# A change to a kernel

A Trainium2 kernel in Tile. Each change is traced through the code before it is run; then its result is given, and at the end why.

## The inputs

From the reference program:

~~~python
D_MODEL = 1024
BATCH = 1
SEQ = 2048
DEPTH = 1
D_MIX = D_MODEL
D_A = D_MIX // 4
D_B = D_MIX // 4
D_C = D_MIX // 2
A_HEADS = 4
A_HEAD_DIM = D_A // A_HEADS
SGU_CHUNK = 128
CONV_WIDTH = 31
C_HEADS = 4
C_HEAD_DIM = D_C // C_HEADS
HGRN_CHUNK = 64
LN_EPS = 1e-5
DEEPNORM_ALPHA = (2 * DEPTH) ** 0.25
DEEPNORM_BETA = (8 * DEPTH) ** -0.25
SPLIT_SIZES = (D_A, D_A, D_A, D_B, D_B, D_B, D_C, D_C, D_C, D_C)
D_IN = 3 * D_A + 3 * D_B + 4 * D_C
_first_inputs = first_inputs
_narrow_inputs = first_inputs
D_MIX_2 = D_MODEL
POOL_WINDOWS = (2, 4, 8, 16)
N_POOL_GROUPS = len(POOL_WINDOWS)
POOL_WIDTH = D_MIX_2 // 4
POOL_GROUP = POOL_WIDTH // N_POOL_GROUPS
DIFF_WIDTH = D_MIX_2 // 2
DIFF_HEAD_DIM = 64
DIFF_HEADS = DIFF_WIDTH // (2 * DIFF_HEAD_DIM)
SB_WIDTH = D_MIX_2 - POOL_WIDTH - DIFF_WIDTH
SB_HEAD_DIM = 64
SB_HEADS = SB_WIDTH // SB_HEAD_DIM
D_IN_2 = POOL_WIDTH + 3 * DIFF_WIDTH + 3 * SB_WIDTH
D_FF = -(-(8 * D_MODEL) // (3 * 256)) * 256
Q_BLOCK = 128
def setup_inputs(seed=0):
    out = dict(first_inputs(seed))
    for name, value in second_inputs(seed + 1).items():
        if name != "x":
            out[name + "_2"] = value
    return out
def setup_inputs(seed=0):
    import zlib
    import numpy as np
    out = dict(_drawn_inputs(seed))
    spreads = {}
    factors = {'lam_q2_2': 64.0, 'lam_k2_2': 64.0}
    for name, (base, spread) in spreads.items():
        noise = np.random.default_rng([zlib.crc32(name.encode()), seed]).standard_normal(out[name].shape)
        drawn = base * np.exp(spread * noise) if base else spread * noise
        out[name] = __import__('jax').numpy.asarray(drawn.astype(out[name].dtype))
    for name, factor in factors.items():
        out[name] = (out[name] * factor).astype(out[name].dtype)
    return out
~~~

## The kernel

This version passes the check below. Parts that the changes do not touch are left out, as marked.

~~~python
from contextlib import ExitStack
import numpy as np
import concourse.bass as bass
import concourse.tile as tile
from concourse import mybir
F32 = mybir.dt.float32
F16 = mybir.dt.float16
BF16 = mybir.dt.bfloat16
U8 = mybir.dt.uint8
AF = mybir.ActivationFunctionType
ALU = mybir.AluOpType
AX = mybir.AxisListType
PSUM = bass.MemoryType.PSUM
DRAM = bass.MemoryType.DRAM
S = 2048
D = 1024
KD = D // 128
NB = S // 512
# ... lines 19 to 23 left out
CONV = 31
HALO = 32
PIECE = 1024
CONV_AHEAD = (0, 2, 4)
LO_POOL = 4
# ... lines 29 to 36 left out
PON = 2
EN = 10
UN = 11
LAST_B = 2
UNITS = (0, 2, 3, 1, 4, 5)
MIX_ROWS = (0, 2)
FF = 2816
NFF = FF // 128
# ... lines 45 to 55 stand in the diff
for _name, _w in (
    ("conv_w", 2 * CONV), ("conv_b", 2), ("conv_g", 2), ("conv_bb", 2), ("lb", 4), ("hg", 4),
    ("sgu_b", 4), ("pscale", 2), ("dg", 1), ("sg", 1),
):
    COLS[_name] = (_n, _n + _w)
    _n += _w
NCOLS = _n
class Kernel:
    def __init__(self, tc, a, out, ctx):
        self.tc, self.nc, self.a, self.out, self.ctx = tc, tc.nc, a, out, ctx
    def pool(self, name, bufs=1, space=None, ctx=None):
        kw = {"space": space} if space is not None else {}
        return (ctx or self.ctx).enter_context(self.tc.tile_pool(name=name, bufs=bufs, **kw))
    def banks(self, name, sizes, ctx):
        pools = [self.pool(f"{name}{j}", n, PSUM, ctx=ctx) for j, n in enumerate(sizes)]
        turns = [p for p, n in zip(pools, sizes) for _ in range(n)]
        def tile():
            turns.append(turns.pop(0))
            return turns[-1].tile([128, 512], F32, tag="pq", name="pq")
        return tile
    def col(self, name, i=0):
        s, _ = COLS[name]
        return self.cols[:, s + i:s + i + 1]
    def setup(self):
        nc, a = self.nc, self.a
        self.const = const = self.pool("const")
        self.tp = self.pool("T", 4)
        self.wp = self.pool("W", 5)
        self.ws = self.pool("WS", 2)
        self.dram = self.pool("dram", 1, DRAM)
# ... lines 86 to 97 left out
    def bcast(self, pool, src, n, tag):
        t = pool.tile([128, n], F32, tag=tag, name=tag)
        self.nc.scalar.dma_start(t, src.rearrange("(o n) -> o n", o=1).to_broadcast([128, n]))
        return t
    def split_w(self, st, shape, pool=None):
        nc = self.nc
        w = (pool or self.wp).tile([128, 2] + shape[1:], F16, tag="w", name="w")
        h, lo = w[:, 0], w[:, 1]
        nc.scalar.copy(h, st)
        nc.gpsimd.tensor_tensor(lo, st, h, ALU.subtract)
        return h, lo
    def weight(self, src, pool=None):
        st = self.ws.tile([128, KD, 128], F32, tag="ws", name="ws")
        self.nc.sync.dma_start(st, src)
        return self.split_w(st, [128, KD, 128], pool)
    def row_weight(self, src, k, pool=None):
        st = self.ws.tile([128, D], F32, tag="ws", name="ws")
        self.nc.sync.dma_start(st, src[k * 128:(k + 1) * 128, :])
        return self.split_w(st, [128, D], pool)
    def gemm_ct(self, w, b, pool=None):
        nc = self.nc
        wh, wl = w
        th, tl = self.T[b]
        ps = (pool or self.pg).tile([128, 512], F32, tag="pg", name="pg")
# ... lines 122 to 130 left out
            st = self.ws.tile([128, KD, 128], F32, tag="ws", name="ws")
# ... lines 132 to 135 left out
    def gemm_tc2(self, w, b, i0):
        nc = self.nc
        wh, wl = [w[:, p].rearrange("p k j c -> p k (j c)") for p in range(2)]
        th, tl = self.T[b]
        ps = self.pg.tile([128, 2, 256], F32, tag="pg", name="pg")
# ... lines 141 to 147 left out
    def load_x(self, b, tiles):
        nc = self.nc
        th = self.tp.tile([128, KD, 512], F16, tag="th", name="th")
        tl = self.tp.tile([128, KD, 512], F16, tag="tl", name="tl")
# ... lines 152 to 162 left out
    def y_scratch(self, name):
        return [
            [self.dram.tile([128, KD, 512], F16, name=f"{name}{b}{p}") for p in "hl"] for b in range(NB)
        ]
    def store(self, yd, k, b, src, scale=None):
# ... lines 168 to 178 left out
    def block1(self):
        self.y1d = self.y_scratch("y1d")
        with ExitStack() as cw:
# ... lines 182 to 198 left out
                return lambda: pool.tile(sh, F32, tag=tag, name="xs")
            tiles = [
# ... lines 201 to 219 left out
    def consts1(self):
# ... lines 221 to 223 left out
        self.A = [self.ma.tile([128, 4, 128], F32, name=f"A{x}") for x in range(2)]
# ... lines 225 to 247 left out
    def hgrn_unit(self, h, b, w):
        nc = self.nc
        wq, wg, wf, wv = w
# ... lines 251 to 270 left out
        ps = self.gemm_ct(wv, b)
# ... lines 272 to 293 left out
        A = self.A[(h * NB + b) % 2]
        L = self.m2.tile([128, 4, 32], F32, tag="L", name="L")
        for i, B in enumerate(STEPS):
# ... lines 297 to 304 left out
            M = 64 if i == 2 else 32
            m, wd = M // (4 * B), x0 + 2 * B
# ... lines 307 to 318 left out
            if i < 2:
                spots = [(slice(0, 128), L)]
            else:
                for j in range(0, 128, 32):
                    nc.scalar.copy(A[j:j + 32, :, j:j + 32], L[j:j + 32])
                spots = [(slice(j, j + 64), A[:, :, j:j + 64]) for j in (0, 64)]
# ... lines 325 to 337 left out
            for j, t in enumerate((q[:, :, 0:B], q[:, :, B:2 * B], g2[:, :, 0], g3)):
                to, by = nx[..., j * B:(j + 1) * B], tv[:, :, 0]
# ... lines 340 to 348 left out
        ps = self.lv.tile([128, 512], F32, tag="lv", name="lv")
# ... lines 350 to 361 left out
        ps = self.pt.tile([128, 4, 128], F32, tag="pt", name="pt")
# ... lines 363 to 368 left out
        for c in range(4):
            first = self.state is None
# ... lines 371 to 387 left out
        ps = self.pt.tile([128, 4, 128], F32, tag="pt", name="pt")
# ... lines 389 to 395 left out
    def conv(self):
        nc = self.nc
        pairs = [self.weight_pair(self.a["w1"], j, self.wc) for j in range(0, 6, 2)]
# ... lines 399 to 402 left out
        for b in range(NB):
# ... lines 404 to 415 left out
            for ct in range(2):
                for j in range(CONV):
                    wcol = self.cols[:, cw0 + ct * CONV + j:cw0 + ct * CONV + j + 1]
                    src = h[:, ct, HALO - (CONV - 1) + j:HALO - (CONV - 1) + j + 512]
# ... lines 420 to 498 left out
    def out_phase(self, cw, blk):
        nc, a = self.nc, self.a
        yp = self.pool(f"oy{blk}", 2, ctx=cw)
        wx = self.pool(f"oW{blk}", 3, ctx=cw)
        row = self.pool(f"orow{blk}", 1, ctx=cw)
        m = self.pool(f"om{blk}", 2, ctx=cw)
        xp = self.pool(f"ox{blk}", 2 - blk, ctx=cw)
        sm = self.pool(f"osm{blk}", 4, ctx=cw)
        pq = self.banks(f"opq{blk}", OPQ, cw)
        w = [self.row_weight(a[("wo1", "wo2")[blk]], k, None if k < 5 else wx) for k in range(KD)]
        gr = self.bcast(row, a[("n1", "n2")[blk]], D, "gr")
        if blk == 0:
            pg = self.bcast(row, a["post_ln_g"], D, "pg")
            pb = self.bcast(row, a["post_ln_b"], D, "pb")
# ... lines 513 to 517 left out
        for b in range(NT // 2):
            y = []
            for p in range(2):
                t = yp.tile([128, KD, 256], F16, tag=f"y{p}", name="y")
                nc.sync.dma_start(t, yd[b // 2][p][:, :, (b % 2) * 256:(b % 2 + 1) * 256])
                y.append(t)
            yh, yl = y
            for c in range(2):
                t = b * 2 + c
                cs, ts = slice(c * 128, (c + 1) * 128), slice(t * 128, (t + 1) * 128)
                if blk == 0:
                    r = m.tile([128, D], F32, tag="r", name="r")
                    nc.scalar.dma_start(r, a["x"][ts, :])
                    st = sm.tile([128, 2, 6], F32, tag="bst", name="bst")
                else:
                    r = self.x2p[len(self.x2)].tile([128, D], F32, tag="x2", name="x2")
                    nc.scalar.dma_start(r, self.x1d[t])
                    self.x2.append(r)
                for n in range(2):
                    ns = slice(n * 512, (n + 1) * 512)
                    ps = pq()
                    for k in range(KD):
                        wh, wl = w[k]
                        nc.tensor.matmul(ps, yh[:, k, cs], wh[:, ns], start=k == 0, stop=False)
                        nc.tensor.matmul(ps, yh[:, k, cs], wl[:, ns], start=False, stop=False)
                        nc.tensor.matmul(ps, yl[:, k, cs], wh[:, ns], start=False, stop=k == KD - 1)
                    if blk == 0:
                        nc.vector.scalar_tensor_tensor(r[:, ns], r[:, ns], ALPHA, ps, ALU.mult, ALU.add)
                        nc.vector.bn_stats(st[:, n], r[:, ns])
                    else:
                        nc.vector.tensor_tensor(r[:, ns], r[:, ns], ps, ALU.add)
                x = r
                if blk == 0:
                    mv = sm.tile([128, 2], F32, tag="mv", name="mv")
                    nc.vector.bn_aggr(mv, st)
                    rs = sm.tile([128, 1], F32, tag="rs", name="rs")
                    self.rstd(rs, mv[:, 1:2], self.eps_ln)
                    nc.vector.tensor_scalar(x, r, mv[:, 0:1], rs, ALU.subtract, ALU.mult)
                    nc.vector.tensor_tensor(x, x, pg, ALU.mult)
                    nc.gpsimd.tensor_tensor(x, x, pb, ALU.add)
                    nc.scalar.dma_start(self.x1d[t], x)
                if t % 4 == 0:
                    newT.append((
                        self.tp.tile([128, KD, 512], F16, tag="th", name="th"),
                        self.tp.tile([128, KD, 512], F16, tag="tl", name="tl"),
                    ))
                xn = xp.tile([128, D], F32, tag="xn", name="xn")
                ss = sm.tile([128, 1], F32, tag="ss", name="ss")
                nc.scalar.activation(xn, x, AF.Square, accum_out=ss)
                self.rstd(ss, ss, self.eps_rms, 1.0 / D)
                nc.vector.scalar_tensor_tensor(xn, x, ss, gr, ALU.mult, ALU.mult)
                hl = m.tile([128, 2, D], F16, tag="hl", name="hl")
                nc.scalar.copy(hl[:, 0], xn)
                nc.vector.tensor_tensor(hl[:, 1], xn, hl[:, 0], ALU.subtract)
                s = slice(t % 4 * 128, (t % 4 + 1) * 128)
                for p in range(2):
                    nc.sync.dma_start_transpose(newT[-1][p][:, :, s], hl[:, p])
# ... lines 575 to 611 stand in the diff
                    ps = pq()
                    for k in range(KD):
                        wh, wl = w[k]
                        nc.tensor.matmul(ps, yh[:, k, cs], wh[:, ns], start=k == 0, stop=False)
# ... lines 616 to 625 stand in the diff
                nc.scalar.activation(xf, r, AF.Square, accum_out=ss)
# ... lines 627 to 665 stand in the diff
            self.ep = self.pool("E", EN, ctx=c2)
            self.up = self.pool("U", UN, ctx=c2)
            self.m = self.pool("am", 2, ctx=c2)
            self.yp = self.pool("ayp", 1, ctx=c2)
            self.one = self.pool("aone", 1, ctx=c2)
            self.sm = self.pool("asm", 4, ctx=c2)
            self.pg = self.pool("pg", PGN, PSUM, ctx=c2)
            self.sc = self.pool("sc", SCN, PSUM, ctx=c2)
            self.po = self.pool("apo", PON, PSUM, ctx=c2)
# ... lines 675 to 678 left out
            self.turn = self.turn2 = 0
            self.later = []
            for u, (kind, k, *w) in enumerate(units):
# ... lines 682 to 685 left out
                for b in range(NB):
                    self.last_rows = self.last_unit and b >= LAST_B
                    while done < min(NB, b + 1 + (LAST_AHEAD if self.last_unit else AHEAD)):
                        gemm(done)
                        done += 1
                    for c, _ in enumerate((self.diff if kind == "diff" else self.stick)(ops, k, b)):
                        if c in MIX_ROWS:
                            next(mix, None)
                        self.later = [(n - 1, f) for n, f in self.later]
                        while self.later and self.later[0][0] <= 0:
                            self.later.pop(0)[1]()
# ... lines 697 to 709 stand in the diff
        self.turn2 += 1
        if self.last_unit and not self.last_rows and self.turn2 % 5 == 2:
            return self.pg.tile([128, 512], F32, tag="pg", name="sc")
        return self.sc.tile([128, 512], F32, tag="sc", name="sc")
    def consts2(self):
        nc, a, const = self.nc, self.a, self.const
        st = self.m.tile([128, 3, 128], F32, tag="o4", name="cst")
        nc.scalar.dma_start(st, a["bias"])
# ... lines 718 to 727 left out
        for j, n in enumerate(("lam_q1", "lam_k1", "lam_q2", "lam_k2")):
            nc.scalar.dma_start(lq[:, j], a[n].rearrange("(o n) -> o n", o=1).to_broadcast([128, 64]))
        d = self.lamd
        for j in range(2):
            nc.vector.tensor_tensor(lq[:, 2 * j], lq[:, 2 * j], lq[:, 2 * j + 1], ALU.mult)
            nc.vector.tensor_reduce(d[:, j:j + 1], lq[:, 2 * j], AX.X, ALU.add)
        nc.scalar.activation(d, d, AF.Exp)
        nc.vector.tensor_tensor(self.nlam, d[:, 0:1], d[:, 1:2], ALU.subtract)
        nc.vector.tensor_scalar(self.nlam, self.nlam, LAM_INIT, -1.0, ALU.add, ALU.mult)
        nc.vector.tensor_scalar(self.dg, self.col("dg"), 1.0 - LAM_INIT, None, ALU.mult)
    def unit_gemm(self, cols):
        nc = self.nc
        wk, wq, wv = [self.weight(self.a["w2"][cols[c]]) for c in (1, 0, 2)]
        ks = [self.up.tile([128, S], F16, tag="u", name=f"k{r}") for r in range(2)]
        vs = [self.up.tile([128, NT // 2, 2, 128], F16, tag="u", name="v") for _ in range(2)]
        qs = []
        def gemm(b):
            bs = slice(b * 512, (b + 1) * 512)
            ps = self.gemm_ct(wk, b)
            kh = self.one.tile([128, 512], F16, tag="kh", name="kh")
            kl = self.one.tile([128, 512], F16, tag="kl", name="kl")
            nc.scalar.copy(kh, ps)
            nc.vector.tensor_tensor(kl, ps, kh, ALU.subtract)
            for r in range(2):
                rs = slice(r * 64, (r + 1) * 64)
# ... lines 753 to 755 left out
            vt = self.one.tile([128, 2, 512], F16, tag="vt", name="vt")
            nc.scalar.copy(vt[:, 0], ps)
            nc.vector.tensor_tensor(vt[:, 1], ps, vt[:, 0], ALU.subtract)
# ... lines 759 to 761 left out
            qq = self.up.tile([128, 2, 2, 512], F16, tag="u", name="q")
            qn = self.one.tile([128, 2, 512], F16, tag="qn", name="qn")
# ... lines 764 to 770 left out
    def scores(self, ops, r, i, strict):
        nc = self.nc
        qs, ks, _ = ops
        q = qs[i // 4][:, r, :, i % 4 * 128:(i % 4 + 1) * 128]
        W = (i + 1) * 128
        out = []
        for p in range(0, W, 512):
# ... lines 778 to 780 left out
            last = p + n == W
# ... lines 782 to 789 left out
    def parts(self, A, free, n, eng):
# ... lines 791 to 800 left out
            e = self.tp.tile([128, 2, PIECE], F32, tag=("th", "tl")[self.turn % 2], name="e")
# ... lines 802 to 813 left out
    def finish(self, o4, k, b, g):
        nc = self.nc
        ps = self.po.tile([128, 4, 128], F32, tag="po", name="pt")
        for c in range(4):
            nc.tensor.transpose(ps[:, c], o4[:, c], self.ident)
        self.store(self.y2d, k, b, ps.rearrange("p c t -> p (c t)"), g)
    def diff(self, ops, k, b):
        nc = self.nc
        o8 = self.m.tile([128, 4, 2, 128], F32, tag="o4", name="o8")
        s4 = self.sm.tile([128, 4], F32, tag="s4", name="s4")
        for c in range(4):
            po = self.po.tile([128, 2, 128], F32, tag="po", name="po")
            i = b * 4 + c
            W = (i + 1) * 128
            E = [(self.etiles(n), n) for n in (min(PIECE, W - p) for p in range(0, W, PIECE))]
            ss = self.sm.tile([128, 2, 4], F32, tag="ss", name="ss")
            for r in range(2):
# ... lines 831 to 838 left out
                for x, (e, n) in enumerate(E):
                    nc.scalar.activation(
                        e[r][:, 0:n], e[r][:, 0:n], AF.Exp, bias=nm[:, len(sc) - 1:len(sc)], scale=-1.0,
                        accum_out=ss[:, r, x:x + 1]
                    )
            m = len(E)
            sums = ss[:, :, 0]
            if m > 1:
                sums = self.sm.tile([128, 2], F32, tag="sums", name="sums")
# ... lines 848 to 853 left out
            for x, ((e1, e2), n) in enumerate(E):
                nc.vector.scalar_tensor_tensor(e1[:, 0:n], e2[:, 0:n], cf, e1[:, 0:n], ALU.mult, ALU.add)
                eng = nc.gpsimd if (i + x) % 4 < LO_POOL else nc.vector
# ... lines 857 to 870 left out
    def head_norm(self, o, d):
        nc = self.nc
        n = 128 // d
        ss = self.sm.tile([128, 4 * n], F32, tag=f"hn{n}", name="hn")
# ... lines 875 to 882 left out
        sv = ss.rearrange("p (c h) -> p c h", h=n).unsqueeze(3).to_broadcast([128, 4, n, d])
        nc.vector.tensor_tensor(ov, ov, sv, ALU.mult)
    def stick(self, ops, k, b):
        nc = self.nc
        o8 = self.m.tile([128, 4, 2, 128], F32, tag="o4", name="o8")
        for c in range(4):
            po = self.po.tile([128, 2, 128], F32, tag="po", name="po")
            i = b * 4 + c
            W = (i + 1) * 128
            for r in range(2):
                sc = self.scores(ops, r, i, True)
                pieces, carry = [], None
                for p0 in reversed(range(0, W, PIECE)):
                    n = min(PIECE, W - p0)
                    g, A = self.etiles(n)
# ... lines 898 to 905 left out
                    nc.vector.tensor_tensor_scan(
                        rev, rev, self.zero.to_broadcast([128, n + 1]), 1.0, ALU.mult, ALU.add
                    )
                    if p0:
                        carry = self.sm.tile([128, 1], F32, tag="carry", name="carry")
                        nc.vector.tensor_copy(carry, g[:, 0:1])
                    nc.gpsimd.tensor_tensor(A[:, 0:n], g[:, 1:n + 1], g[:, 0:n], ALU.subtract)
                    pieces.append((self.parts(A, g, n, nc.vector), p0 // 128, n // 128))
                self.spread(pieces, ops, slice(r * 64, (r + 1) * 64), po[:, :, r * 64:(r + 1) * 64])
# ... lines 915 to 917 left out
        def done():
            self.head_norm(o4, 64)
            self.finish(o4, k, b, self.col("sg"))
        self.later.append((LAST_DELAY if self.last_unit else DELAY, done))
    def pool_mixer(self, ct):
        nc = self.nc
        P, n = 16, 512
        last = self.one.tile([128, P], F32, tag="tail", name="last")
        w = self.weight(self.a["w2"][ct])
        nc.gpsimd.memset(last, 0.0)
        for b in range(NB):
            u = self.one.tile([128, P + n], F32, tag="qn", name="u")
            nc.gpsimd.tensor_copy(u[:, 0:P], last)
            nc.scalar.copy(u[:, P:P + n], self.gemm_ct(w, b))
            nc.gpsimd.tensor_copy(last, u[:, n:n + P])
            cur, prev, W = u, None, 1
            for x in range(2 + 2 * ct):
                dst = self.one.tile([128, P + n], F32, tag=f"m{x % 2}", name="win")
                nc.gpsimd.tensor_tensor(
                    dst[:, 2 * W - 1:P + n], cur[:, 2 * W - 1:P + n], cur[:, W - 1:P + n - W], ALU.add
                )
                cur, prev, W = dst, cur, 2 * W
            for src, h in ((prev, slice(0, 64)), (cur, slice(64, 128))):
                o = P
                if b == 0:
                    first = slice(P, 2 * P)
                    nc.vector.tensor_tensor(cur[h, first], src[h, first], self.invcnt[h, ct, 0:P], ALU.mult)
                    nc.vector.tensor_tensor(cur[h, first], cur[h, first], u[h, first], ALU.subtract)
                    o = 2 * P
                rest = slice(o, P + n)
                nc.vector.scalar_tensor_tensor(
                    cur[h, rest], src[h, rest], self.invcnt[h, ct, P:P + 1], u[h, rest], ALU.mult, ALU.subtract
                )
            ps = self.pg.tile([128, 512], F32, tag="pg", name="pm")
# ... lines 952 to 1151 stand in the diff
    x = f["x"][0]
    a["x"] = np.ascontiguousarray(x)
    a["xT"] = np.ascontiguousarray(x.T).reshape(KD, 128, S)
    def tiles(w, cols):
        return np.stack([w[:, c:c + 128].reshape(KD, 128, 128).transpose(1, 0, 2) for c in cols])
    order = [768, 1024, 896, 1152, 1280, 1408]
    for h in range(4):
        order += [1536 + 128 * h, 3072 + 128 * h, 2048 + 128 * h, 2560 + 128 * h]
    order += [128 * j for j in range(6)]
    a["w1"] = tiles(f["w_in"][0], order)
# ... lines 1162 to 1165 left out
    a["n1"], a["n2"] = f["norm1_g_2"][0], f["norm2_g_2"][0]
# ... lines 1167 to 1181 left out
    a["w2"] = tiles(f["w_in_2"][0], range(0, 2560, 128))
    a["wo2"] = f["w_out_2"][0]
    a["wg"] = tiles(f["w_gate_2"][0], range(0, FF, 128))
    a["wu"] = tiles(f["w_up_2"][0], range(0, FF, 128))
    a["wd"] = f["w_down_2"][0]
# ... lines 1187 to 1189 left out
    a["final_g"] = f["final_norm_g_2"]
# ... lines 1191 to 1194 left out
    for i, B in enumerate(STEPS):
        M = 64 if i == 2 else 32
# ... lines 1197 to 1199 left out
    masks.append(s % 32 == np.arange(32))
# ... lines 1201 to 1230 left out
~~~

## The check

Each version is built for the chip and then run in the instruction-level simulator with its race detector on. The run must end, and the outputs must be finite and agree with the reference within bounds. A version can fail by a data race, a semaphore race, a deadlock, NaN or inf, wrong values, a read of memory that it has not written, or a refusal by the build. The simulator fills memory that was never written with NaN and refuses most reads of bytes that still belong to an earlier tile. Tile gives a tile its slot at its first write; tiles of one tag take their slots in the order in which the code first writes them, while other ready work may be reordered; a deadlock over slots is found when the kernel is built.

## Change 1, to the kernel above

~~~diff
--- before.py
+++ after.py
@@ -45,11 +45,9 @@
 STEPS = (1, 4, 16)
 OPQ = (2, 2, 2)
 UPQ = (2, 4)
-X2 = (1, 7)
+CHUNKS = (3, 3, 3, 2)
 MASKS = ((0, 24, 40), (48, 72, 88), (96, 144, 176))
 NMASK = 224
-GROUPS = (slice(0, 2), slice(2, 4), slice(4, 6), slice(6, 7))
-MIDS = 1
 QS = (0, 1, 6, 3, 4, 5, 2)
 COLS = {}
 _n = 0
@@ -575,37 +573,35 @@
         self.T = newT
     def out2(self, cw):
         nc, a = self.nc, self.a
-        xp = self.pool("ux", 3, ctx=cw)
+        gen = self.pool("gen", 8, ctx=cw)
+        xp = self.pool("ux", 2, ctx=cw)
         sp = self.pool("us", 1, ctx=cw)
-        one = self.pool("uo", 1, ctx=cw)
+        hp = self.pool("uh", 6, ctx=cw)
         m = self.pool("um", 2, ctx=cw)
         sm = self.pool("usm", 4, ctx=cw)
         pq = self.banks("upq", UPQ, cw)
-        w = [self.row_weight(a["wo2"], k, None if k < 5 else self.gen) for k in range(KD)]
-        self.x2 = []
-        self.x2d = [self.dram.tile([128, D], F32, name=f"x2d{t}") for t in range(8)]
-        self.t7d = [self.dram.tile([128, 7, 4, 512], F16, name=f"t7d{p}") for p in "hl"]
+        w = [self.row_weight(a["wo2"], k, None if k < 5 else gen) for k in range(KD)]
+        self.x2d = [self.dram.tile([128, 2, D], F32, name=f"x2d{t}") for t in range(8)]
+        slots = [(self.x7, "x7")] * 6 + [(self.tp, "th")] * 4 + [(self.tp, "tl")] * 4
         self.T7 = [
-            [self.tp.tile([128, 4, 2, 512] if j < 3 else [128, 2, 4, 512], F16, tag=tag, name=tag) for j in range(4)]
-            for tag in ("th", "tl")
+            [pool.tile([128, 4, 2, 512], F16, tag=tag, name=tag) for pool, tag in slots[7 * h:7 * h + 7]]
+            for h in range(2)
         ]
-        spare, gr = [self.T7[p][3][:, 1].rearrange("p t n -> p (t n)").bitcast(F32) for p in range(2)]
-        spare = spare.rearrange("p (x n) -> p x n", x=2)
-        nc.scalar.dma_start(gr, a["n2"].rearrange("(o n) -> o n", o=1).to_broadcast([128, D]))
+        gr = self.bcast(self.ws, a["n2"], D, "ws")
         for u in range(4 * NB // 2):
             half, tp = u // 4, u % 4
             if tp % 2 == 0:
                 ys = []
                 for q in range(2):
                     for p in range(2):
-                        t = self.gen.tile([128, KD, 256], F16, tag="w", name="y")
+                        t = gen.tile([128, KD, 256], F16, tag="w", name="y")
                         nc.sync.dma_start(t, self.y2d[2 * half + q][p][:, :, tp * 128:tp * 128 + 256])
                         ys.append(t)
             xs = []
             cs = slice(tp % 2 * 128, tp % 2 * 128 + 128)
             for q in range(2):
                 yh, yl = ys[2 * q:2 * q + 2]
-                r = (m if half else self.x2p[len(self.x2)]).tile([128, D], F32, tag="x2", name="x2")
+                r = m.tile([128, D], F32, tag="x2", name="x2")
                 nc.sync.dma_start(r, self.x1d[8 * half + 4 * q + tp])
                 for n in range(2):
                     ns = slice(n * 512, (n + 1) * 512)
@@ -616,10 +612,7 @@
                         nc.tensor.matmul(ps, yh[:, k, cs], wl[:, ns], start=False, stop=False)
                         nc.tensor.matmul(ps, yl[:, k, cs], wh[:, ns], start=False, stop=k == KD - 1)
                     nc.vector.tensor_tensor(r[:, ns], r[:, ns], ps, ALU.add)
-                if half:
-                    nc.sync.dma_start(self.x2d[4 * q + tp], r)
-                else:
-                    self.x2.append(r)
+                nc.sync.dma_start(self.x2d[u][:, q], r)
                 xn = xp.tile([128, 2, 512], F32, tag="xn", name="xn")
                 xf = xn.rearrange("p h n -> p (h n)")
                 ss = sm.tile([128, 1], F32, tag="ss", name="ss")
@@ -627,39 +620,32 @@
                 self.rstd(ss, ss, self.eps_rms, 1.0 / D)
                 nc.vector.scalar_tensor_tensor(xf, r, ss, gr, ALU.mult, ALU.mult)
                 xs.append(xn)
-            s4 = sp.tile([128, 1, 512], F32, tag="s4", name="s4")
-            self.seven(xs[0], xs[1], spare[:, 0], spare[:, 1], s4[:, 0], nc.vector)
-            hl = [m.tile([128, 7, 512], F16, tag="hl", name="hl") for _ in range(2)]
-            self.seven_parts(
-                (xs[0], xs[1], spare, s4), [hl[0][:, s] for s in GROUPS], [hl[1][:, s] for s in GROUPS], nc.vector
-            )
-            if half == 0:
+            s3 = sp.tile([128, 3, 512], F32, tag="s3", name="s3")
+            self.seven(xs[0], xs[1], *[s3[:, j] for j in range(3)], nc.vector)
+            for j, src in enumerate((xs[0], xs[1], s3[:, 0:2], s3[:, 2:3])):
+                n = src.shape[1]
+                hl = [hp.tile([128, 2, 512], F16, tag="hl", name="hl")[:, 0:n] for _ in range(2)]
+                nc.scalar.copy(hl[0], src)
+                nc.vector.tensor_tensor(hl[1], src, hl[0], ALU.subtract)
                 for p in range(2):
-                    for j in range(4):
-                        n = min(2, 7 - 2 * j)
-                        to = self.T7[p][j][:, tp] if n == 2 else self.T7[p][j][:, 0:1, tp]
+                    i = 7 * p + 2 * j
+                    if n == 2 and i % 2 == 0:
+                        spots = [(self.T7[half][i // 2][:, tp], hl[p])]
+                    else:
+                        spots = [
+                            (self.T7[half][(i + x) // 2][:, tp, (i + x) % 2:(i + x) % 2 + 1], hl[p][:, x:x + 1])
+                            for x in range(n)
+                        ]
+                    for to, of in spots:
                         nc.sync.dma_start_transpose(
-                            to.rearrange("p x (k t) -> p (x k) t", t=128),
-                            hl[p][:, 2 * j:2 * j + n].rearrange("p x n -> p (x n)"),
+                            to.rearrange("p x (k t) -> p (x k) t", t=128), of.rearrange("p x n -> p (x n)")
                         )
-            else:
-                for p in range(2):
-                    tt = one.tile([128, 7, 512], F16, tag="tt", name="tt")
-                    nc.sync.dma_start_transpose(
-                        tt.rearrange("p q (k t) -> p (q k) t", t=128), hl[p].rearrange("p q n -> p (q n)")
-                    )
-                    nc.sync.dma_start(self.t7d[p][:, :, tp], tt)
-        self.x2 = [self.x2[2 * (t % 4) + t // 4] for t in range(8)]
     def seven(self, r1, r2, s1, s2, s4, eng=None):
         eng = eng or self.nc.gpsimd
         eng.tensor_tensor(s1, r2[:, 0], r2[:, 1], ALU.add)
         eng.tensor_tensor(r2[:, 0], r1[:, 0], r2[:, 0], ALU.subtract)
         eng.tensor_tensor(s2, s1, r1[:, 0], ALU.subtract)
         eng.tensor_tensor(s4, r1[:, 1], s2, ALU.subtract)
-    def seven_parts(self, srcs, his, los, eng):
-        for src, h, lo in zip(srcs, his, los):
-            self.nc.scalar.copy(h, src)
-            eng.tensor_tensor(lo, src, h, ALU.subtract)
     def block2(self):
         self.y2d = self.y_scratch("y2d")
         with ExitStack() as c2:
@@ -697,13 +683,10 @@
             for _, f in self.later:
                 f()
         with ExitStack() as c3:
-            self.gen = self.pool("gen", 9, ctx=c3)
-            x2p = [self.pool(f"x2{j}", n, ctx=c3) for j, n in enumerate(X2)]
-            self.x2p = [p for p, n in zip(x2p, X2) for _ in range(n)]
+            self.x7 = self.pool("x7", 6, ctx=c3)
             with ExitStack() as cw:
                 self.out2(cw)
-            with ExitStack() as cw:
-                self.ffn(cw)
+            self.ffn()
     def etile(self):
         return self.ep.tile([128, PIECE + 8], F32, tag="e", name="e")
     def score_tile(self):
@@ -952,200 +935,199 @@
             nc.tensor.matmul(ps, self.poolw[:, ct], cur[:, P:P + n], start=True, stop=True)
             self.store(self.y2d, ct, b, ps, self.col("pscale", ct))
             yield
-    def part(self, p, q):
-        t = self.T7[p][q // 2]
-        return t[:, :, q % 2] if q < 6 else t[:, 0]
-    def ffn(self, cw):
+    def part(self, half, p, q):
+        i = 7 * p + q
+        return self.T7[half][i // 2][:, :, i % 2]
+    def ffn(self):
+        self.md = [
+            [self.dram.tile([128, 4, 14, 128], F16, name=f"md{f}{h}") for h in range(2)] for f in range(NFF // 2)
+        ]
+        with ExitStack() as cw:
+            pc = self.pool("pc2", 3, PSUM, ctx=cw)
+            pb = self.pool("pb", 3, PSUM, ctx=cw)
+            pa = self.pool("pa", 2, PSUM, ctx=cw)
+            self.psums = ((pa, "pa"), (pb, "pb"), (pc, "pc"))
+            with ExitStack() as c1:
+                self.ffn_in(c1)
+            with ExitStack() as c1:
+                self.ffn_out(c1)
+    def seven_weights(self, b1, b2, inner, wt, pools, eng):
+        nc = self.nc
+        r1, r2 = [self.ws.tile([128, 2, 512], F32, tag="ws", name="ws") for _ in range(2)]
+        nc.sync.dma_start(r1, b1)
+        nc.sync.dma_start(r2, b2)
+        t = wt.tile([128, 3, 512], F32, tag="wt", name="wt")
+        if inner:
+            b11, b21, b12, b22, swap = r1[:, 0], r1[:, 1], r2[:, 0], r2[:, 1], 0
+        else:
+            b11, b12, b21, b22, swap = r1[:, 0], r1[:, 1], r2[:, 0], r2[:, 1], 1
+        nc.gpsimd.tensor_tensor(b12, b12, b11, ALU.subtract)
+        nc.gpsimd.tensor_tensor(t[:, 0], b22, b12, ALU.subtract)
+        nc.gpsimd.tensor_tensor(t[:, 1], t[:, 0], b11, ALU.subtract)
+        nc.gpsimd.tensor_tensor(t[:, 2], b21, t[:, 0], ALU.subtract)
+        g = []
+        for src, (h, lo) in zip((r1, r2, t), pools):
+            nc.scalar.copy(h, src)
+            eng.tensor_tensor(lo, src, h, ALU.subtract)
+            g.append([(h[:, j], lo[:, j]) for j in range(src.shape[1])])
+        (w11, x), (y, w22), (t2, t3, t4) = g
+        w21, t1 = (y, x) if swap else (x, y)
+        return w11, w21, w22, t4, t1, t2, t3
+    def tiles3(self):
+        return [pool.tile([128, 512], F32, tag=tag, name=tag) for pool, tag in self.psums]
+    def ffn_in(self, cw):
         nc, a = self.nc, self.a
+        wx = [self.pool(f"fW{j}", 1, ctx=cw) for j in range(2)]
         wt = self.pool("fwt", 1, ctx=cw)
-        wx = [self.pool("fW0", 1, ctx=cw)]
-        s1p = self.pool("fs1", 1, ctx=cw)
-        wx.append(self.pool("fW1", 1, ctx=cw))
-        ms = self.pool("fms", 1, ctx=cw)
-        wd = self.pool("fwd", 1, ctx=cw)
-        mp = self.pool("mid", MIDS, ctx=cw)
-        hp = self.pool("fh", 1, ctx=cw)
-        sm = self.pool("fsm", 4, ctx=cw)
-        pc = self.pool("pc2", 3, PSUM, ctx=cw)
-        pb = self.pool("pb", 3, PSUM, ctx=cw)
-        pa_ = self.pool("pa", 2, PSUM, ctx=cw)
-        self.turn, self.turn3 = 0, 1
-        spare = [self.T7[p][3][:, 1].rearrange("p t n -> p (t n)").bitcast(F32) for p in range(2)]
-        fg = self.bcast(self.gen, a["final_g"], D, "w")
-        def weights(parts, pools, eng):
-            b1, b2, inner = parts
-            self.turn3 += 1
-            pool, tag = ((self.ws, "ws"), (self.gen, "w"))[self.turn3 % 2]
-            r1, r2 = [pool.tile([128, 2, 512], F32, tag=tag, name="ws") for _ in range(2)]
-            nc.sync.dma_start(r1, b1)
-            nc.sync.dma_start(r2, b2)
-            t = wt.tile([128, 3, 512], F32, tag="wt", name="wt")
-            if inner:
-                b11, b21, b12, b22, swap = r1[:, 0], r1[:, 1], r2[:, 0], r2[:, 1], 0
-            else:
-                b11, b12, b21, b22, swap = r1[:, 0], r1[:, 1], r2[:, 0], r2[:, 1], 1
-            nc.gpsimd.tensor_tensor(b12, b12, b11, ALU.subtract)
-            nc.gpsimd.tensor_tensor(t[:, 0], b22, b12, ALU.subtract)
-            nc.gpsimd.tensor_tensor(t[:, 1], t[:, 0], b11, ALU.subtract)
-            nc.gpsimd.tensor_tensor(t[:, 2], b21, t[:, 0], ALU.subtract)
-            g = []
-            for src, (pool, tag), n in zip((r1, r2, t), pools, (2, 2, 3)):
-                w = pool.tile([128, 2, n, 512], F16, tag=tag, name="w7")
-                nc.scalar.copy(w[:, 0], src)
-                eng.tensor_tensor(w[:, 1], src, w[:, 0], ALU.subtract)
-                g.append([(w[:, 0, j], w[:, 1, j]) for j in range(n)])
-            (w11, x), (y, w22), (t2, t3, t4) = g
-            w21, t1 = (y, x) if swap else (x, y)
-            return w11, w21, w22, t4, t1, t2, t3
-        gu = [[(self.wp, "w"), (self.wp, "w"), (x, "wc")] for x in wx]
-        dn = [(self.gen, "w"), (self.gen, "w"), (wd, "dc")]
-        def tiles():
-            return [
-                pool.tile([128, 512], F32, tag=tag, name=tag)
-                for pool, tag in ((pa_, "pa"), (pb, "pb"), (pc, "pc"))
-            ]
-        def proj(w, first):
-            A = [self.part(p, q).rearrange("p t (k s) -> p t k s", s=128) for q in QS for p in range(2)]
-            pa, pb_, pc_ = tiles()
+        sp = self.pool("fs", 1, ctx=cw)
+        hp = self.pool("fh", 4, ctx=cw)
+        mp = self.pool("mid", 1, ctx=cw)
+        def weights(src, f, j, eng):
+            ws = [(self.wp, "w", 2), (self.wp, "w", 2), (wx[j], "wc", 3)]
+            ws = [pool.tile([128, 2, n, 512], F16, tag=tag, name="w7") for pool, tag, n in ws]
+            return self.seven_weights(src[f], src[f + 1], True, wt, [(w[:, 0], w[:, 1]) for w in ws], eng)
+        def proj(w, half, h, first):
+            pa, pb, pc = self.tiles3()
             def prod(i, ps, start):
                 wh, wl = [t.rearrange("p (k c) -> p k c", c=128) for t in w[i - 1]]
-                ah, al = A[2 * (i - 1):2 * i]
+                ah, al = [
+                    self.part(half, p, QS[i - 1]).rearrange("p t (k s) -> p t k s", s=128) for p in range(2)
+                ]
                 for k in range(4):
                     nc.tensor.matmul(ps, wh[:, k], ah[:, :, k], start=start and k == 0, stop=False, skip_group_check=True)
                     nc.tensor.matmul(ps, wh[:, k], al[:, :, k], start=False, stop=False, skip_group_check=True)
                     nc.tensor.matmul(ps, wl[:, k], ah[:, :, k], start=False, stop=k == 3, skip_group_check=True)
-            self.turn += 1
-            s1 = s1p.tile([128, 512], F32, tag="s1", name="s1")
-            if self.turn == 1:
-                u = self.gen.tile([128, 2, 512], F32, tag="w", name="u")
-                u2, u3 = u[:, 0], u[:, 1]
-            else:
-                u2, u3 = [sp[:, self.turn % 2 * 512:self.turn % 2 * 512 + 512] for sp in spare]
+            def emit(j, src):
+                dst = h[j // 2][:, j % 2]
+                if first:
+                    nc.scalar.activation(dst, src, AF.Silu)
+                else:
+                    nc.vector.tensor_tensor(dst, dst, src, ALU.mult)
+            s1 = sp.tile([128, 512], F32, tag="s1", name="s1")
+            u = sp.tile([128, 2, 512], F32, tag="u", name="u")
+            u2, u3 = u[:, 0], u[:, 1]
             prod(1, pa, True)
             nc.scalar.copy(s1, pa)
-            prod(6, pb_, True)
-            nc.vector.tensor_tensor(u2, s1, pb_, ALU.add)
-            prod(5, pc_, True)
+            prod(6, pb, True)
+            nc.vector.tensor_tensor(u2, s1, pb, ALU.add)
+            prod(5, pc, True)
             prod(2, pa, False)
-            self.emit(first, 0, pa)
-            prod(7, pb_, False)
-            nc.vector.tensor_tensor(u3, s1, pb_, ALU.add)
-            nc.vector.tensor_tensor(u3, u3, pc_, ALU.add)
-            self.emit(first, 3, u3)
-            prod(4, pb_, False)
-            nc.vector.tensor_tensor(s1, s1, pb_, ALU.add)
-            self.emit(first, 2, s1)
-            prod(3, pc_, False)
-            nc.vector.tensor_tensor(u2, u2, pc_, ALU.add)
-            self.emit(first, 1, u2)
-        def down(pairs, tp, end=False):
-            ts = slice(tp * 128, (tp + 1) * 128)
-            x1, x2 = self.x2[tp], self.x2[4 + tp]
+            emit(0, pa)
+            prod(7, pb, False)
+            nc.vector.tensor_tensor(u3, s1, pb, ALU.add)
+            nc.vector.tensor_tensor(u3, u3, pc, ALU.add)
+            emit(3, u3)
+            prod(4, pb, False)
+            nc.vector.tensor_tensor(s1, s1, pb, ALU.add)
+            emit(2, s1)
+            prod(3, pc, False)
+            nc.vector.tensor_tensor(u2, u2, pc, ALU.add)
+            emit(1, u2)
+        wg = weights(a["wg"], 0, 0, nc.vector)
+        for f in range(0, NFF, 2):
+            wu = weights(a["wu"], f, 1, nc.vector)
+            for half in range(2):
+                h = [hp.tile([128, 2, 512], F32, tag="h", name="h") for _ in range(2)]
+                proj(wg, half, h, True)
+                if half and f + 2 < NFF:
+                    wg = weights(a["wg"], f + 2, 0, nc.gpsimd)
+                proj(wu, half, h, False)
+                s3 = sp.tile([128, 3, 512], F32, tag="s3", name="s3")
+                self.seven(h[0], h[1], *[s3[:, j] for j in range(3)], nc.vector)
+                for j, src in enumerate((h[0], h[1], s3)):
+                    n = src.shape[1]
+                    mid = mp.tile([128, 4, n, 2, 128], F16, tag=f"mid{j}", name="mid")
+                    to = mid.rearrange("p t x l c -> p x l t c")
+                    for x in range(n):
+                        sv = src[:, x].rearrange("p (t c) -> p t c", c=128)
+                        nc.scalar.copy(to[:, x, 0], sv)
+                        nc.vector.tensor_tensor(to[:, x, 1], sv, to[:, x, 0], ALU.subtract)
+                    nc.sync.dma_start(
+                        self.md[f // 2][half][:, :, 4 * j:4 * j + 2 * n], mid.rearrange("p t x l c -> p t (x l) c")
+                    )
+    def ffn_out(self, cw):
+        nc, a = self.nc, self.a
+        wd = [self.pool(f"wd{j}", 1, ctx=cw) for j in range(max(CHUNKS))]
+        wt = self.pool("gwt", 1, ctx=cw)
+        mp = self.pool("gm", 2, ctx=cw)
+        sp = self.pool("gs", 1, ctx=cw)
+        sm = self.pool("gsm", 4, ctx=cw)
+        fg = self.bcast(sp, a["final_g"], D, "fg")
+        rows = []
+        for t in range(8):
+            r = self.tp.tile([128, 2, D], F32, tag=("th", "tl")[t % 2], name="x2")
+            nc.sync.dma_start(r, self.x2d[t])
+            rows.append(r)
+        def weights(f, c, j):
+            if c % 2:
+                h, lo = [wd[j].tile([128, 7, 512], F16, tag=p, name="wd") for p in "hl"]
+            else:
+                h, lo = [self.x7.tile([128, 7, 512], F16, tag="x7", name="wd") for _ in range(2)]
+            pools = [(h[:, s], lo[:, s]) for s in (slice(0, 2), slice(2, 4), slice(4, 7))]
+            src = [a["wd"][(2 * f + x) * 128:(2 * f + x + 1) * 128].rearrange("p (h n) -> p h n", h=2) for x in range(2)]
+            return self.seven_weights(*src, False, wt, pools, nc.vector)
+        def down(pairs, tp):
+            x1, x2 = rows[tp][:, 0], rows[tp][:, 1]
             l, r = slice(0, 512), slice(512, 1024)
-            pa, pb_, pc_ = tiles()
+            pa, pb, pc = self.tiles3()
             add = lambda x, y: nc.vector.tensor_tensor(x, x, y, ALU.add)
-            def common():
-                nc.gpsimd.tensor_tensor(x1[:, r], x1[:, r], s1, ALU.add)
-                xv = x2.rearrange("p (h n) -> p h n", h=2)
-                nc.gpsimd.tensor_tensor(xv, xv, s1.unsqueeze(1).to_broadcast([128, 2, 512]), ALU.add)
             def prod(i, ps, start, stop):
                 for mid, w in pairs:
-                    mh, ml = mid[i - 1]
+                    mh, ml = [mid[:, 2 * QS[i - 1] + p] for p in range(2)]
                     wh, wl = w[i - 1]
-                    nc.tensor.matmul(ps, mh[:, ts], wh, start=start, stop=False, skip_group_check=True)
-                    nc.tensor.matmul(ps, mh[:, ts], wl, start=False, stop=False, skip_group_check=True)
-                    nc.tensor.matmul(ps, ml[:, ts], wh, start=False, stop=True, skip_group_check=True)
+                    nc.tensor.matmul(ps, mh, wh, start=start, stop=False, skip_group_check=True)
+                    nc.tensor.matmul(ps, mh, wl, start=False, stop=False, skip_group_check=True)
+                    nc.tensor.matmul(ps, ml, wh, start=False, stop=True, skip_group_check=True)
                     start = False
-            if end:
-                s1 = self.gen.tile([128, 2, 512], F32, tag="w", name="d1")[:, 0]
-            else:
-                s1 = hp.tile([128, 512], F32, tag="d1", name="d1")
+            s1 = sp.tile([128, 512], F32, tag="d1", name="d1")
             prod(1, pa, True, False)
             nc.scalar.copy(s1, pa)
-            if end:
-                common()
-            prod(6, pb_, True, False)
-            add(x1[:, r], pb_)
-            prod(5, pc_, True, False)
-            add(x2[:, r], pc_)
+            nc.gpsimd.tensor_tensor(x1[:, r], x1[:, r], s1, ALU.add)
+            xv = x2.rearrange("p (h n) -> p h n", h=2)
+            nc.gpsimd.tensor_tensor(xv, xv, s1.unsqueeze(1).to_broadcast([128, 2, 512]), ALU.add)
+            prod(6, pb, True, False)
+            add(x1[:, r], pb)
+            prod(5, pc, True, False)
+            add(x2[:, r], pc)
             prod(2, pa, False, True)
             add(x1[:, l], pa)
-            prod(7, pb_, False, False)
-            add(x2[:, r], pb_)
-            prod(3, pc_, False, True)
-            add(x1[:, r], pc_)
-            prod(4, pb_, False, True)
-            add(x2[:, l], pb_)
-            if not end:
-                common()
-        def finish(half, tp):
+            prod(7, pb, False, False)
+            add(x2[:, r], pb)
+            prod(3, pc, False, True)
+            add(x1[:, r], pc)
+            prod(4, pb, False, True)
+            add(x2[:, l], pb)
+        def finish(tp):
             for q in range(2):
-                x = self.x2[4 * q + tp]
+                x = rows[tp][:, q]
                 ss = sm.tile([128, 2], F32, tag="fs", name="fs")
-                sq = ms.tile([128, 3, 512], F32, tag="sums", name="sq")
                 for n in range(2):
-                    nc.scalar.activation(sq[:, n], x[:, n * 512:(n + 1) * 512], AF.Square, accum_out=ss[:, n:n + 1])
+                    sq = sp.tile([128, 512], F32, tag="sq", name="sq")
+                    nc.scalar.activation(sq, x[:, n * 512:(n + 1) * 512], AF.Square, accum_out=ss[:, n:n + 1])
                 nc.vector.tensor_tensor(ss[:, 0:1], ss[:, 0:1], ss[:, 1:2], ALU.add)
                 self.rstd(ss[:, 0:1], ss[:, 0:1], self.eps_rms, 1.0 / D)
                 nc.vector.scalar_tensor_tensor(x, x, ss[:, 0:1], fg, ALU.mult, ALU.mult)
-                t = 8 * half + 4 * q + tp
+                t = 8 * (tp // 4) + 4 * q + tp % 4
                 nc.sync.dma_start(self.out[t * 128:(t + 1) * 128, :], x)
-        for half in range(2):
-            if half:
-                self.x2 = []
-                for t in range(8):
-                    r = self.x2p[len(self.x2)].tile([128, D], F32, tag="x2", name="x2")
-                    nc.sync.dma_start(r, self.x2d[t])
-                    self.x2.append(r)
-                for q in (0, 5, 4, 1, 2, 3, 6):
-                    for p in range(2):
-                        nc.sync.dma_start(self.part(p, q), self.t7d[p][:, q])
-            last = NFF - 2
-            def gate(f):
-                pools = dn if half and f == 0 else gu[0]
-                return weights((a["wg"][f], a["wg"][f + 1], True), pools, nc.vector if f == 0 else nc.gpsimd)
-            before = None
-            wg = gate(0)
-            for f in range(0, NFF, 2):
-                self.h = h = [self.gen.tile([128, 2, 512], F32, tag="w", name="h") for _ in range(2)]
-                wu = weights((a["wu"][f], a["wu"][f + 1], True), gu[1], nc.vector)
-                proj(wg, True)
-                for tp in range(2):
-                    if before and f < last:
-                        down([before], tp)
-                rows = [a["wd"][(f + j) * 128:(f + j + 1) * 128] for j in range(2)]
-                if f < last:
-                    wg = gate(f + 2)
-                else:
-                    wd_ = weights((*rows, False), gu[0], nc.gpsimd)
-                proj(wu, False)
-                for tp in range(2, 4):
-                    if before and f < last:
-                        down([before], tp)
-                sums = ms.tile([128, 3, 512], F32, tag="sums", name="sums")
-                self.seven(h[0], h[1], *[sums[:, j] for j in range(3)], eng=nc.vector)
-                third = (mp, "w") if f < last else (wx[1], "wc")
-                mid = [
-                    pool.tile([128, 2, n, 512], F16, tag=tag, name="mid")
-                    for (pool, tag), n in zip(((self.gen, "w"), (self.gen, "w"), third), (2, 2, 3))
-                ]
-                self.seven_parts(
-                    (h[0], h[1], sums), [t[:, 0] for t in mid], [t[:, 1] for t in mid], nc.vector
-                )
-                flat = [(t[:, 0, x], t[:, 1, x]) for t, n in zip(mid, (2, 2, 3)) for x in range(n)]
-                if f < last:
-                    wd_ = weights((*rows, False), dn, nc.vector)
-                before, prev = ([flat[q] for q in QS], wd_), before
-            for tp in range(4):
-                down([prev, before], tp, bool(half))
-                finish(half, tp)
-    def emit(self, first, j, src):
-        nc = self.nc
-        dst = self.h[j // 2][:, j % 2]
-        if first:
-            nc.scalar.activation(dst, src, AF.Silu)
-        else:
-            nc.vector.tensor_tensor(dst, dst, src, ALU.mult)
+        at = 0
+        turn = 0
+        sets = [weights(j, 0, j) for j in range(CHUNKS[0])]
+        for c, n in enumerate(CHUNKS):
+            nxt = []
+            for tp in range(8):
+                if tp == 1 and c + 1 < len(CHUNKS):
+                    nxt = [weights(at + n + j, c + 1, j) for j in range(CHUNKS[c + 1])]
+                pairs = []
+                for j in range(n):
+                    turn += 1
+                    pool, tag = (mp, "m") if turn % 7 in (2, 5) else (self.wp, "w")
+                    m = pool.tile([128, 14, 128], F16, tag=tag, name="mid")
+                    nc.sync.dma_start(m, self.md[at + j][tp // 4][:, tp % 4])
+                    pairs.append((m, sets[j]))
+                down(pairs, tp)
+                if c == len(CHUNKS) - 1:
+                    finish(tp)
+            at, sets = at + n, nxt
 def host(inp):
     f = {n: np.asarray(v) for n, v in inp.items()}
     a = {}
~~~

### Trace

1. Diff, in order.
 - Constants: `X2`, `GROUPS`, `MIDS` go; `CHUNKS = (3, 3, 3, 2)` comes.
 - `out2`: local `gen` (8), `ux` 2, `us`, `uh` 6. `x2d` becomes eight `[128, 2, D]` DRAM tiles. `T7` becomes 2 x 7 tiles in tags `x7`, `th`, `tl`. `gr` moves to tag `ws`.
 - The residual always goes to `x2d[u][:, q]`. Transposes now go to `spots` for both halves.
 - `block2`: pool `x7` (6); `ffn()` takes no context.
 - `ffn` splits into `ffn_in` (writes DRAM `md`) and `ffn_out` (reads it). `seven_weights`, `tiles3` and `part(half, p, q)` are new.

2. Removed names: does anything still read `X2`, `GROUPS`, `MIDS`, `self.gen`, `self.x2p`, `t7d` or `emit`? `out_phase` reads `self.x2p` only when `blk` is not 0. The printed second path uses `out2`, which no longer names it. The printed new code reads none of the others, save that `proj` calls an `emit` which it now defines itself.

3. T7 slots. `slots[7 * h:7 * h + 7]` gives half 0 six `x7` and one `th`; half 1 gets three `th` and four `tl`. That is 6, 4 and 4, matching 6, 4 and 4 buffers. One tile is 4*2*512*2 = 8192 bytes, the size of the `th` tile `[128, 8, 512]` F16. The older T and E tiles are no longer read, so all 14 can be live.

4. T7 contents, with `i = 7 * p + 2 * j`. For p=0, i is 0, 2, 4, 6; the first three write whole pairs, and i=6 with n=1 writes tile 3 side 0. For p=1, i is 7, 9, 11, 13; 7 writes tile 3 side 1 and tile 4 side 0, 9 writes 4/1 and 5/0, 11 writes 5/1 and 6/0, and 13 writes 6/1. Every side of tiles 0 to 6 is written, for tp 0 to 3. `part` reads `i // 2`, `i % 2` with the same numbering, so no unwritten bytes are read.

5. Transposes: F16, 128 partitions, SBUF destination, all from `nc.sync`. The Trainium skill (DMA: Bandwidth & Descriptors) says that transposes on two streams corrupt each other and that the plain form needs HWDGE. There is one stream here and SP is HWDGE. Input `[128, 512n]` and output `[128, 4n, 128]` agree in size.

6. Token order. At u=5, half=1 and tp=1, y comes from block 2+q, column 128, and x1 from row 8+4q+1. `x2d[5][:, q]` is written. In `finish`, tp=5 gives t = 8*1+4q+1. u=0 and u=7 give 4q and 8+4q+3 by both formulas.

7. `out2` slots. `w` takes 5 of `wp` and 3 of `gen`; four y tiles make 7 of 8. The next four wait for the old four after their last matmuls, which need no later y. `gr` takes one `ws` slot after all row weights are split, and the other is not asked for until `ffn_in`. Two `xn` are live with 2 buffers; the next pair waits for the hl copies of this one, which have six slots rotating two at a time.

8. `ffn_in` weights. `wg` and `wu` hold two `wp` tiles each, 4 of 5, plus one `wc` each. At half 1 `weights(a["wg"], f + 2, ...)` follows `proj(wg, half, h, True)`, so the old `wg` has no later reader: 2 `wu` + 2 new = 4. Next `wu` follows `proj(wu, 1)`. At f=20 no new `wg` is made. No cycle.

9. `proj` PSUM. pa: product 1 starts, s1 is copied, product 2 accumulates. pb: 6, then 7, then 4. pc: 5, then 3. Each start clears its own bank, and each tile is one bank: 2+3+3 = 8. The Trainium skill (PSUM) makes `first_mm` clear the whole bank; no second group shares one. The partial reads sit between accumulations and Tile orders them.

10. `md`. j=0, 1, 2 write entries 0:4, 4:8 and 8:14, with n = 2, 2, 3. Inside, `(x l)` gives 2x+l, so part q, piece p is at 2q+p. `down` reads `mid[:, 2 * QS[i - 1] + p]`, the same index. Could `ffn_out` load before the store? Tile tracks the DRAM tile and waits. 11 f values and 2 halves cover all loads: at + j ends at 9+1 = 10.

11. Weight algebra. `inner=True` uses b11, b21, b12, b22 with swap 0, as the removed code did; wd uses swap 1. The returned tuple is the same. wd rows `(2 * f + x) * 128` end at (2*10+1)*128+128 = 2816.

12. `ffn_out` slots. Rows: 8 tiles of 8192 bytes in 4 `th` and 4 `tl`, free once `ffn_in` has read T7. Chunk 0 takes 6 `x7`. At c=0, tp=1, chunk 1 takes `wd` h and l once each. At c=1, chunk 2 asks for 6 `x7`, whose chunk 0 readers are all earlier. At c=2, chunk 3 asks for four `wd` tiles whose chunk 1 readers are earlier. The m tiles need at most 3 at once from 5+2 slots. No slot deadlock.

13. `down` start and stop. With 3 pairs, product 1 starts on the first matmul only, then `start = False`. Products 2, 7, 3 and 4 continue their banks. `common` now comes before the product 6 add on x1 right; addition order is the only difference. GpSimd touches only SBUF rows and s1.

14. Space, per partition. tp 65536, wp 20480, ws 8192: 94208. `out2` adds x7 49152, gen 32768, ux 8192, us 6144, uh 12288, um 8192: 116736, total 210944. The Trainium skill gives about 208 KiB, leaving about 1,900 bytes for const and usm. The old `out2` had 36864+32768+12288+2048+7168+22528 = 113664, so growth is 3072 bytes. `cols` (84 x 4 = 336) and an F32 `ident` (512) fit, but const's allocations lie in left-out lines, so the total cannot be finished. `ffn_in` adds 49152+12288+6144+12288+16384+14336 = 110592. `ffn_out` adds 49152+43008+6144+7168+8192 = 113664. Only `out2` exceeds the old peak.

15. Weighing. Indices, slots, banks and transposes close on printed lines. The riskiest new access is the `x7` reuse by wd weights, closed by Tile's release after the last T7 read and by the six-for-six count. What remains is the narrow space margin in `out2`, which printed lines cannot show to be exceeded. The forecast is a pass, with a build refusal for space as the alternative.

Verdict before the run: it passes the check (chance of passing: 75 in 100).

### Result

The version was refused by the build.

~~~text
ValueError: Not enough space for pool "um" with 8 kb per partition, max_allocated=0 in MemoryType.SB. There was 6.6875 kb per partition left
  Pool allocated at kernel.py:66
  line 1210, in kernel: program(tc, args, out)
  line 1193, in program: with ExitStack() as ctx:
~~~

## Trying a fix

The build refuses pool `um`: two F32 `x2` tiles of `[128, D]` need 8 kb per partition, and 6.6875 kb were left, so 1.3125 kb are missing. Step 14 left this total open. The printed pools before `um` take 94208 bytes outside `out2`, then `x7` 49152, `gen` 32768, `ux` 8192, `us` 6144 and `uh` 12288. `const` likely holds most of the rest. The added line `hp = self.pool("uh", 6, ctx=cw)` takes it over the edge. A repair has to free 1.3125 kb and room for `usm`, opened after `um`. One `hl` slot is 2048 bytes. Only two `hl` tiles have to be live together, whereas `x7`, the `xn` pair and the y tiles in `gen` each serve a count that the change needs.

~~~diff
--- before.py
+++ after.py
@@ -577,5 +577,5 @@
         xp = self.pool("ux", 2, ctx=cw)
         sp = self.pool("us", 1, ctx=cw)
-        hp = self.pool("uh", 6, ctx=cw)
+        hp = self.pool("uh", 5, ctx=cw)
         m = self.pool("um", 2, ctx=cw)
         sm = self.pool("usm", 4, ctx=cw)
~~~

With five slots 8.6875 kb remain before `um` and 704 bytes after it; four `ss` slots at 32 bytes take 128. `ffn_in` needs 110592 bytes and `ffn_out` 113664 plus `gsm`, both below the 115392 that `out2` had available. An `hl` pair waits only for transposes of earlier pairs, whose T7 slots are already free to take, so no cycle arises. What remains is a fault hidden behind this refusal, in the rewritten feed-forward part. Chance of passing: 85 in 100.

The patched version passed the check.

The run confirms that one `hl` slot less lets every pool fit; the patched version was not run on a chip. The patch cures the fault and gives up only one rotation slot in `uh`. The reason given against `gen`, "a count that the change needs", is false for its eighth slot: step 7 counts seven live tiles, so `gen` at 7 would likely have served; no run tried it.

## Why change 1 failed

The rule comes from the message: a pool must fit in what is left of the partition beneath every pool still open.

What protected these lines before was a smaller sum. In the passing kernel, the `out2` pools with the outer `gen` and `x2` pools took 113664 bytes and left about 1728 before `usm`. The change adds 3072, and 3072 - 1728 is the 1344 bytes that were missing.

On a chip. The build refuses this version, so no program exists and nothing reaches a chip.

The trace in hindsight. Step 14 found the place and stopped short. Its pool sums are right, but it wrote "`cols` (84 x 4 = 336) and an F32 `ident` (512) fit", counting two constants against about 1,900 bytes, and left the rest open. Step 15 then turned an open sum into a pass.

Printed uses show more of them. `self.poolw[:, ct]` multiplies an F32 `cur` into 128 rows over two `ct`: likely 1024 bytes. `self.invcnt[h, ct, P:P + 1]` with P = 16 needs 2 x 17 x 4 = 136.

Padded to 32 bytes, `cols`, `ident`, `poolw` and `invcnt` already make 352 + 512 + 1024 + 160 = 2048. `zero`, `lamd`, `nlam`, `dg`, `eps_ln`, `eps_rms` and the `usm` pool come on top. That sum presumes that they sit in `const`, as `consts2` suggests.

Step 7 is loose: of the next four y tiles, the first takes the eighth `gen` slot without waiting. The verdict does not change.

To carry over. When a re-pooling raises the peak and the pools that can be summed leave little room, list every long-lived constant that the printed code reads, size each from its slices with padding, and add the small pools opened last before calling it a fit.
